# A change to a kernel

A Trainium2 kernel in raw Bass. Each change is traced through the code before it is run; then its result is given, and at the end why.

## The inputs

From the reference program:

~~~python
D_MODEL = 1024
BATCH = 1
SEQ = 1024
DEPTH = 1
DEC_BATCH = 1
DEC_SEQ = 64
PAST_LEN = 1024
CHUNK = 64
WINDOW = 128
WINDOW_CHUNKS = WINDOW // CHUNK
HEAD_DIM = 64
ATTN_HEADS = 8
KV_HEADS = 2
ATTN_GROUP = ATTN_HEADS // KV_HEADS
RET_HEADS = 8
RET_HEAD_DIM = 64
ATTN_WIDTH = ATTN_HEADS * HEAD_DIM
KV_WIDTH = KV_HEADS * HEAD_DIM
RET_WIDTH = RET_HEADS * RET_HEAD_DIM
MIX_WIDTH = ATTN_WIDTH + RET_WIDTH
IN_WIDTH = ATTN_WIDTH + 2 * KV_WIDTH + 4 * RET_WIDTH
PEER_HEADS = 8
PEER_KEYS = 128
PEER_EXPERTS = PEER_KEYS * PEER_KEYS
PEER_QDIM = 256
PEER_HALF = PEER_QDIM // 2
PEER_TOPK = 16
PEER_BLOCK = 128
EPS = 1e-6
NEG_INF = -1e30
kernel_name = "hymba_swa_retention_peer_stream_step"
_drawn_inputs = setup_inputs
def setup_inputs(seed: int = 0) -> dict:
    key = jax.random.key(seed)
    ks = jax.random.split(key, 18)
    f32 = jnp.float32
    nrm = lambda k, shape, scale: jax.random.normal(k, shape, f32) * scale
    return {
        "x_prompt": nrm(ks[0], (BATCH, SEQ, D_MODEL), 1.0),
        "x_sample": nrm(ks[1], (DEC_BATCH, DEC_SEQ, D_MODEL), 1.0),
        "cache_attn_k": nrm(ks[2], (DEPTH, DEC_BATCH, WINDOW, KV_HEADS, HEAD_DIM), 1.0),
        "cache_attn_v": nrm(ks[3], (DEPTH, DEC_BATCH, WINDOW, KV_HEADS, HEAD_DIM), 1.0),
        "state_ret": nrm(ks[4], (DEPTH, DEC_BATCH, RET_HEADS, RET_HEAD_DIM, RET_HEAD_DIM), 1.0),
        "attn_norm_g": 1.0 + nrm(ks[5], (DEPTH, D_MODEL), 0.01),
        "w_in": nrm(ks[6], (DEPTH, D_MODEL, IN_WIDTH), D_MODEL ** -0.5),
        "attn_sinks": nrm(ks[7], (DEPTH, ATTN_HEADS), 0.5),
        "ret_norm_g": 1.0 + nrm(ks[8], (DEPTH, RET_WIDTH), 0.01),
        "w_out": nrm(ks[9], (DEPTH, MIX_WIDTH, D_MODEL), MIX_WIDTH ** -0.5),
        "ffn_norm_g": 1.0 + nrm(ks[10], (DEPTH, D_MODEL), 0.01),
        "peer_w_q": nrm(ks[11], (DEPTH, D_MODEL, PEER_HEADS * PEER_QDIM), D_MODEL ** -0.5),
        "peer_sub_keys": nrm(ks[12], (DEPTH, PEER_HEADS, 2, PEER_KEYS, PEER_HALF), PEER_HALF ** -0.5),
        "peer_u": nrm(ks[13], (DEPTH, PEER_EXPERTS, D_MODEL), D_MODEL ** -0.5),
        "peer_v": nrm(ks[14], (DEPTH, PEER_EXPERTS, D_MODEL), 0.5),
        "final_norm_g": 1.0 + nrm(ks[15], (D_MODEL,), 0.01),
    }
def setup_inputs(seed=0):
    import zlib
    import numpy as np
    out = dict(_drawn_inputs(seed))
    spreads = {}
    factors = {'attn_sinks': 77.236, 'ret_norm_g': 55.908, 'final_norm_g': 187.697, 'ffn_norm_g': 20.294}
    for name, (base, spread) in spreads.items():
        noise = np.random.default_rng([zlib.crc32(name.encode()), seed]).standard_normal(out[name].shape)
        drawn = base * np.exp(spread * noise) if base else spread * noise
        out[name] = __import__('jax').numpy.asarray(drawn.astype(out[name].dtype))
    for name, factor in factors.items():
        out[name] = (out[name] * factor).astype(out[name].dtype)
    return out
~~~

## The kernel

This version passes the check below. Parts that the changes do not touch are left out, as marked.

~~~python
from contextlib import ExitStack
import numpy as np
import concourse.bass as bass
from concourse import mybir
ALU = mybir.AluOpType
ACT = mybir.ActivationFunctionType
F32 = mybir.dt.float32
I32 = mybir.dt.int32
U32 = mybir.dt.uint32
AX_X = mybir.AxisListType.X
P = 128
D = 1024
KC = D // P
CHUNK = 64
WINDOW = 128
HD = 64
HEADS = 8
KVH = 2
RH = 8
AW = HEADS * HD
KVW = KVH * HD
RW = RH * HD
IN_W = AW + 2 * KVW + 4 * RW
C_KA, C_VA = AW, AW + KVW
C_QR = AW + 2 * KVW
C_KR, C_VR, C_GT = C_QR + RW, C_QR + 2 * RW, C_QR + 3 * RW
PH = 8
NKEY = 128
TOPK = 16
HC = 2 * PH
EPS = 1e-6
SLOTS = PH * TOPK
PROMPT_BLOCKS = 8
NBLK = PROMPT_BLOCKS + 1
SAMPLE = PROMPT_BLOCKS
MASKED_DIST = 1e30 * 256
WCOLS = 256
N_IN, N_OUT, N_Q = IN_W // WCOLS, D // WCOLS, 2 * PH * 128 // WCOLS
PIECES = N_IN + N_OUT + N_Q
WRING = 3
EARLY = 8
# ... lines 42 to 50 stand in the diff
def u_slots(b):
# ... lines 52 to 68 stand in the diff
    return 2 if b == 0 else next(blocks.index(b) for blocks, _ in PHASES if b in blocks)
def sharing(b):
    return [c for c in range(b + 1) if place(c) == place(b)]
QUAD = 4
PIECE = 16
LEAD = 8
# ... lines 75 to 83 stand in the diff
    vs = [("v", v, k) for k in range(first, min(end, rows(v)))] if v is not None else []
    lead = LEAD if us else 0
    items = [("load", u, 0)] * bool(us) + us[:lead // 2]
    if vs and not first:
        items.append(("spread", v, 0))
    items += us[lead // 2:lead]
    if prev[1] is not None:
        items.append(("final", prev[1], 0))
    if not vs:
        return items + us[lead:] + [("weights", u, 0)]
    at, n = lead, len(vs) // QUAD
    for q in range(n):
# ... lines 96 to 101 stand in the diff
        items += us[at:to]
        if us and at < len(us) == to:
# ... lines 104 to 109 stand in the diff
        items = []
        for seg in segs:
            items += seg_items(prev, seg)
# ... lines 113 to 121 stand in the diff
        for kind, b, k in items:
            if kind == "u":
# ... lines 124 to 129 stand in the diff
    SPARE = 6
    def __init__(self, blocks, items):
        g = len(blocks)
        begun = blocks == PHASES[1][0]
        self.slots = len(items)
        at, self.base = 0.0, {}
# ... lines 136 to 144 left out
        for n, (kind, u, _) in enumerate(items):
# ... lines 146 to 151 left out
    def slot(self, step, n, part=0.0):
        at = self.base[step] + self.width[step] * (n - self.done.get(step, 0) + part)
        n = int(at / self.total * (self.slots - self.SPARE)) if self.slots else 0
        return max([n] + [end for start, end in self.floors if at >= start])
def shape_constants():
# ... lines 157 to 160 left out
    dist = np.where(valid, np.abs(q[:, None] - k[None, :]), MASKED_DIST).astype(np.float32)
    lg = np.log(1.0 - 2.0 ** (-5.0 - np.arange(RH))).astype(np.float32).astype(np.float64)
    scale = HD ** -0.5
    j, i = np.arange(P)[:, None], np.arange(P)[None, :]
    seen = (j // CHUNK) <= (i // CHUNK)
# ... lines 166 to 169 left out
    for h in range(RH):
        g = np.exp(lg[h])
        decay[:, h % 2, h // 2] = np.where(seen, g ** np.abs(i - j), 0.0) * scale
        half = slice(HD * (h % 2), HD * (h % 2) + HD)
        gin[half, h // 2] = g ** (np.arange(P) + 1.0)
        gout[:, 0, h] = g ** (P - 1.0 - np.arange(P)) * scale
# ... lines 176 to 186 stand in the diff
                       new_k_sample, new_v_sample, new_s_sample):
    u_table, v_table = peer_u[0], peer_v[0]
    w_views = [w[0].rearrange("(k p) n -> p k n", p=P) for w in (w_in, w_out, peer_w_q)]
# ... lines 190 to 202 left out
    with ExitStack() as ctx:
        def sb(name, shape, dt=F32):
            return ctx.enter_context(nc.sbuf_tensor(name, shape, dt))
        def sem(name):
            return ctx.enter_context(nc.semaphore(name))
# ... lines 208 to 231 stand in the diff
        proj_of, pq_of = {0: early[:, 0:IN_W]}, {0: early[:, 0:HC * P]}
        for blocks, _ in PHASES[1:]:
            for g, b in enumerate(blocks):
# ... lines 235 to 241 stand in the diff
            assert off[0] <= WORK
            return work[:, off[0] - n:off[0]]
        KW = WINDOW + P
# ... lines 245 to 256 left out
        squares = part(RW)
# ... lines 258 to 265 left out
        best_v = part(PH * TOPK).rearrange("p (h k) -> p h k", k=TOPK)
        top_i = part(HC * TOPK).bitcast(U32).rearrange("p (c k) -> p c k", k=TOPK)
        best_p = part(PH * TOPK).bitcast(U32).rearrange("p (h k) -> p h k", k=TOPK)
        pos_u = part(2 * SLOTS).bitcast(U32).rearrange("p (s n) -> p s n", s=2)
        off[0] = 0
# ... lines 271 to 284 stand in the diff
        g_stat = sb("g_stat", [P, 2, PH])
        u_idx = sb("u_idx", [P, UBUF, SLOTS], I32)
        v_idx = sb("v_idx", [P, VBUF, P], I32)
# ... lines 288 to 299 stand in the diff
        keys_in = sem("keys_in")
        x_landed = [sem(f"x_landed{g}") for g in range(3)]
        w_landed = [sem(f"w_landed{i}") for i in range(WRING)]
        x1_stored = [sem(f"x1_stored{g}") for g in range(3)]
# ... lines 304 to 309 stand in the diff
        act_step = sem("act_step")
        cleared = sem("cleared")
        keys_tr = sem("keys_tr")
# ... lines 313 to 335 left out
        first_experts = sem("first_experts")
        expert_ready = sem("expert_ready")
        expert_tr, expertT_ready = sem("expert_tr"), sem("expertT_ready")
# ... lines 339 to 344 stand in the diff
        block = ctx.enter_context(nc.Block())
        class Threader:
            def __init__(self, item):
                self.item = item
            def phase(self, n):
                blocks, _ = PHASES[n]
                self.pace, self.todo, self.at = Pace(blocks, PLAN[n]), PLAN[n], 0
            def upto(self, n):
                while self.at < min(n, len(self.todo)):
                    self.item(*self.todo[self.at])
                    self.at += 1
            def step(self, name, n, part=0.0):
                self.upto(self.pace.slot(name, n, part))
            def rest(self):
                self.upto(len(self.todo))
        class Chain:
            def __init__(self, eng, own):
                self.eng, self.own, self.count, self.last = eng, own, {}, None
            def put(self, ins, signal=None):
                signal = signal or self.own
                ins.then_inc(signal, 1)
                self.count[signal.name] = self.count.get(signal.name, 0) + 1
                self.last = (signal, self.count[signal.name])
            def settle(self):
                self.eng.wait_ge(*self.last)
# ... lines 370 to 382 stand in the diff
                b0, G = blocks[0], len(blocks)
                m = n - WRING
                if m < 0 and b0:
                    sp.wait_ge(q_done, N_Q * b0)
                elif 0 <= m < N_IN:
                    sp.wait_ge(in_done, N_IN * b0 + (m + 1) * G)
                elif N_IN <= m < N_IN + N_OUT:
                    sp.wait_ge(out_done, N_OUT * b0 + (m - N_IN + 1) * G)
                elif m >= 0:
                    sp.wait_ge(q_done, N_Q * b0 + (m - N_IN - N_OUT + 1) * G)
                sp.dma_start(wbuf[:, n % WRING], w_piece(n)).then_inc(w_landed[n % WRING], 16)
            def stream(blocks, ns):
                b0, G = blocks[0], len(blocks)
                for n in ns:
# ... lines 397 to 407 left out
                    if m == N_IN + N_OUT:
                        for g, b in enumerate(blocks):
                            th.step("norm2", g)
                            T = rows(b)
                            sp.wait_ge(x1_ready, N_OUT * b0 + (N_OUT - 1) * G + g + 1)
# ... lines 413 to 418 stand in the diff
                    sp.wait_ge(h2_ready, users[-2] + 1)
                    sp.wait_ge(x1_stored[g], 16 * (len(users) - 1))
                sp.dma_start(x_of[b][0:rows(b), :], x_rows(b)).then_inc(x_landed[g], 16)
            def store_window_and_state(b):
                T = rows(b)
                sp.wait_ge(proj_ready, N_IN * NBLK)
                for c, old, dst_p, dst_s in ((C_KA, cache_k, new_k_prompt, new_k_sample),
                                             (C_VA, cache_v, new_v_prompt, new_v_sample)):
                    dst = (dst_s if b == SAMPLE else dst_p)[0, 0].rearrange("t h d -> t (h d)")
                    sp.dma_start(dst[WINDOW - T:WINDOW, :], proj_of[b][0:T, c:c + KVW]).then_inc(side_stored, 16)
                    if b == SAMPLE:
                        sp.wait_ge(cache_in, 64)
                        sp.dma_start(dst[0:WINDOW - T, :], old[T:WINDOW, :]).then_inc(side_stored, 16)
                sp.wait_ge(state_ready, b + 1)
                dst = (new_s_sample if b == SAMPLE else new_s_prompt)[0, 0].rearrange("(a e) d f -> e d a f", e=2)
                for e in range(2):
# ... lines 435 to 441 stand in the diff
                G = len(blocks)
                if not G:
                    th.rest()
                    continue
                b0 = blocks[0]
                if b0 == 0:
                    load_x(0)
                    sp.dma_start(const[:], tables).then_inc(consts_in, 16)
                    for t, src in ((g_attn, attn_norm_g[0]), (g_ffn, ffn_norm_g[0]), (g_ret, ret_norm_g[0]),
                                   (sinks, attn_sinks[0]), (g_fin, final_norm_g)):
                        sp.dma_start(t[:], src.partition_broadcast(P)).then_inc(consts_in, 16)
                    sp.dma_start(sims[:, :, :], peer_sub_keys[0].rearrange("h c n d -> n (h c) d")
                                 ).then_inc(keys_in, 16)
                    sp.dma_start(cache_k[:], cache_attn_k[0, 0].rearrange("t h d -> t (h d)")).then_inc(cache_in, 16)
                    sp.dma_start(cache_v[:], cache_attn_v[0, 0].rearrange("t h d -> t (h d)")).then_inc(cache_in, 16)
                    old = state_ret[0, 0].rearrange("(a e) d f -> e d a f", e=2)
                    for e in range(2):
                        half = slice(HD * e, HD * e + HD)
                        sp.dma_start(state_s[half, :, :], old[e]).then_inc(cache_in, 16)
# ... lines 461 to 473 left out
                if blocks[-1] == SAMPLE:
                    th.step("peer", G - 1, 0.98)
                    sp.wait_ge(expert_ready, 2 * NBLK)
                    low, high = slice(0, 64), slice(64, 128)
                    for buf, i, cols in ((u_idx, SAMPLE % UBUF, high), (u_gate, SAMPLE % UBUF, high),
                                         (u_x, SAMPLE % UXBUF, slice(0, D))):
                        width = cols.stop - cols.start
                        sp.dma_start(buf[high, i, 0:width], buf[low, i, cols]).then_inc(sample_packed, 16)
                th.rest()
            sp.wait_ge(y_stored, 16 * NBLK)
            sp.wait_ge(side_stored, 16 * 10)
            for b in (0, PROMPT_BLOCKS - 1, SAMPLE):
                sp.wait_ge(x1_stored[place(b)], 16 * len(sharing(b)))
        @block.gpsimd
        def _(pool):
            pool.memset(spread[:], 0.0).then_inc(cleared, 1)
# ... lines 490 to 501 stand in the diff
                if kind == "u":
                    i, n = b % UBUF, u_before(b) + k
                    if b == 0 and k == 0:
                        pool.wait_ge(first_experts, 1)
                        pool.wait_ge(x1_stored[place(0)], 16)
                    if k == (SLOTS // 2 if b == 0 else 0):
                        pool.wait_ge(expert_ready, 2 * b + 1)
                        if b == SAMPLE:
                            pool.wait_ge(sample_packed, 48)
                    gather(order["u", n], u_table, u_idx[:, i, k:k + 1])
                elif kind == "v":
                    i, n, t = b % VBUF, v_before(b) + k, v_token(b, k)
                    if k == 0:
                        pool.wait_ge(expertT_ready, b + 1)
                    gather(order["v", n], v_table, v_idx[:, i, t:t + 1])
            th = Threader(item)
            for n_phase, (blocks, _) in enumerate(PHASES):
                th.phase(n_phase)
                th.rest()
        @block.scalar
        def _(act):
# ... lines 523 to 543 stand in the diff
                        act.wait_ge(sample_packed, 48)
                    if b:
                        ch.settle()
# ... lines 547 to 552 stand in the diff
                act.wait_ge(weightT_ready, v + 1)
                if n >= 2:
                    act.wait_ge(summed, (n - 1) * PIECE // QUAD)
                else:
                    act.wait_ge(cleared, 3)
# ... lines 558 to 576 stand in the diff
                if ch.last:
                    ch.settle()
                ch.put(nc.scalar.activation(junk[0:T, :], x_of[b][0:T, :], ACT.Square,
                                            accum_out=norm_s[0:T, g:g + 1]), sq)
# ... lines 581 to 584 left out
            def squares_1(blocks):
                for g, b in enumerate(blocks):
                    th.step("norm1", g)
                    act.wait_ge(x_landed[place(b)], 16 * len(sharing(b)))
# ... lines 589 to 597 left out
            def projected(blocks, pieces):
                G = len(blocks)
                for p in pieces:
                    for g, b in enumerate(blocks):
# ... lines 602 to 605 left out
                        dst, src = proj_of[b][0:T, p * WCOLS:(p + 1) * WCOLS], ps[0:T, 2 + m % 2, 0:WCOLS]
                        if p < KVH:
                            dst = proj_of[b][0:T, 0:AW].rearrange("p (j v d) -> p j v d", v=KVH, d=HD)[:, :, p, :]
                            src = src.rearrange("p (j d) -> p j d", d=HD)
                        ch.put(copy(dst, src), proj_ready)
            th = Threader(item)
            for n_phase, (blocks, _) in enumerate(PHASES):
# ... lines 613 to 631 left out
                for g, b in enumerate(blocks):
# ... lines 633 to 657 left out
                    for i in range(4):
                        act.wait_ge(probs_tr, 4 * b + i + 1)
                        src = ps[:, i, :].rearrange("p (h s q) -> p h s q", h=2, s=2)
# ... lines 661 to 693 left out
                if blocks[-1] == SAMPLE:
                    act.wait_ge(side_stored, 16 * 10)
# ... lines 696 to 724 left out
        def _(dve):
            ch = Chain(dve, vec_step)
            v_ = nc.vector
            def item(kind, b, k):
                if kind == "u":
# ... lines 730 to 735 stand in the diff
                n = u_before(u) + k
                if k == 0:
                    dve.wait_ge(ux_ready, u + 1)
                    if u:
                        dve.wait_ge(weight_ready, u)
                row = await_tile(dve, "u", n)
                ch.put(v_.tensor_tensor_reduce(out=row, in0=row, in1=ux_ps, scale=1.0, scalar=0.0,
                                               op0=ALU.mult, op1=ALU.add, accum_out=hidden[:, k:k + 1]), dots_done)
            def weights(u):
# ... lines 745 to 752 left out
                else:
                    ch.put(v_.memset(weight[:], 0.0))
                    ch.settle()
                    for half in (slice(0, 64), slice(64, 128)):
# ... lines 757 to 775 stand in the diff
                                               in1=g_fin[0:T, :], op0=ALU.mult, op1=ALU.mult), y_ready)
            def norm(b, g, sq, ms, sd, gain, out, out_sem):
                T = rows(b)
# ... lines 779 to 784 left out
                def last():
                    ch.put(v_.scalar_tensor_tensor(out=out[0:T, :], in0=x_of[b][0:T, :],
                                                   scalar=norm_s[0:T, 6 + g:7 + g], in1=gain[0:T, :],
                                                   op0=ALU.mult, op1=ALU.mult), out_sem)
# ... lines 789 to 817 left out
            for n_phase, (blocks, _) in enumerate(PHASES):
# ... lines 819 to 826 left out
                for g, b in enumerate(blocks):
# ... lines 828 to 852 left out
                    for e in range(2):
                        dve.wait_ge(ret_done, 2 * b + e + 1)
                        src = ps[0:T, e, :].rearrange("p (a i) -> p a i", i=P)[:, :, 0:T]
# ... lines 856 to 938 left out
                for g, b in enumerate(blocks):
# ... lines 940 to 952 left out
                    for h0, h1 in ((0, PH // 2), (PH // 2, PH)) if b == 0 else ((0, PH),):
# ... lines 954 to 958 left out
                        shape = [T, H, TOPK, TOPK]
# ... lines 960 to 1006 left out
                    if b >= VBUF:
                        dve.wait_ge(summed, quads_before(b - VBUF) + v_quads(b - VBUF))
                    ch.put(v_.tensor_copy(v_idx[:, b % VBUF, 0:T], ps[:, 0, 0:T]), expertT_ready)
                th.rest()
        @block.tensor
        def _(pe):
# ... lines 1013 to 1024 stand in the diff
                tiles = [await_tile(pe, "v", v_before(v) + QUAD * q + i) for i in range(QUAD)]
                for c in range(2):
                    for i, (t, tile) in enumerate(zip(tokens, tiles)):
                        j = 32 * (t // 32)
                        at = 32 * ((QUAD * q + i) % (2 * PIECE)) + 31 - t % 32
                        mm = pe.matmul(ps[j:j + 32, B_ACC + c, :], spread[:, at:at + 32],
                                       tile[:, 512 * c:512 * c + 512], start=(t % 32 == 0),
                                       stop=(t % 32 == 31), skip_group_check=True)
                mm.then_inc(summed, 1)
            def transposed(bank, T, src, count, signal, width=P):
                for c in range(count):
                    mm = pe.transpose(ps[0:width, bank, c * P:c * P + T], src(c), ident[0:T, 0:T])
                mm.then_inc(signal, 1)
# ... lines 1038 to 1056 left out
            def product(grp, name, first, p, m, b, signal):
                n, T = first + p, rows(b)
                pe.wait_ge(w_landed[n % WRING], 16 * (grp * len(range(n % WRING, PIECES, WRING)) + n // WRING + 1))
                for k in range(KC):
                    if k == KC // 2:
                        th.step(name, m, 0.5)
                    mm = pe.matmul(ps[0:T, 2 + m % 2, 0:WCOLS], act_of[b][:, k, 0:T], wbuf[:, n % WRING, k, :],
                                   start=(k == 0), stop=(k == KC - 1))
                mm.then_inc(signal, 1)
# ... lines 1066 to 1068 left out
            for n_phase, (blocks, _) in enumerate(PHASES):
# ... lines 1070 to 1090 left out
                for g, b in enumerate(blocks):
# ... lines 1092 to 1106 left out
                    for h in range(HEADS):
                        half = slice(HD * (h // 4), HD * (h // 4) + HD)
                        c = (h % 2) * KW
                        mm = pe.matmul(ps[0:T, h // 2, c + lo:c + hi], qT[half, h % 4, 0:T], kT_win[half, lo:hi],
# ... lines 1111 to 1114 left out
                    for e in range(2):
                        pe.wait_ge(scores_read, 4 * b + e + 1)
                        half = slice(HD * e, HD * e + HD)
                        for a in range(RH // 2):
                            mm = pe.matmul(ps[0:T, e, a * P:a * P + T], krT[half, a, 0:T], qrT[half, a, 0:T],
# ... lines 1120 to 1232 left out
def kernel(**inputs):
# ... lines 1234 to 1238 left out
    for name, a in feeds:
        arrays[f"in_{name}_dram"] = a
        args.append(nc.dram_tensor(f"in_{name}_dram", a.shape, mybir.dt.from_np(a.dtype), kind="ExternalInput").ap())
    for i, shape in enumerate(_OUTS):
        args.append(nc.dram_tensor(f"out_{i}_dram", shape, F32, kind="ExternalOutput").ap())
# ... lines 1244 to 1246 left out
~~~

## The check

Each version is built for the chip and then run in the instruction-level simulator with its race detector on. The run must end, and the outputs must be finite and agree with the reference within bounds. A version can fail by a data race, a semaphore race, a deadlock, NaN or inf, wrong values, a read of memory that it has not written, or a refusal by the build. The simulator fills memory that was never written with NaN and refuses most reads of bytes that still belong to an earlier tile.

## Change 1, to the kernel above

~~~diff
--- before.py
+++ after.py
@@ -42,9 +42,10 @@
 EARLY_LOADS = EARLY + 2
 UXBUF = 2
 UBUF = 4
-VBUF = 5
+VBUF = 6
+WTBUF = 6
 WORK = 6144
-RING = 14
+RING = 13
 SLOPES = [2.0 ** (-8.0 * (h + 1) / HEADS) for h in range(HEADS)]
 def rows(b):
     return CHUNK if b == SAMPLE else P
@@ -52,17 +53,19 @@
     return SLOTS // 2 if b == SAMPLE else SLOTS
 def u_before(b):
     return SLOTS * b
+DENSE = [3, 4, 5]
+V_AT = {b: i for i, b in enumerate(b for b in range(NBLK) if b not in DENSE)}
 def v_before(b):
-    return P * b
+    return P * V_AT[b]
 def v_token(b, i):
     groups = rows(b) // 32
     return 32 * (i % groups) + i // groups
 PHASES = [
     ([0], []),
     ([1, 2], [(0, None), (None, 0, 0, 64)]),
-    ([3, 4], [(1, 0, 64, 128), (2, 1)]),
-    ([5, 6], [(3, 2), (4, 3)]),
-    ([7, 8], [(5, 4), (6, 5)]),
+    ([3, 4], [(1, 0, 64, 128), (2, 1, 0, 64)]),
+    ([5, 6], [(3, 1, 64, 128), (4, 2, 0, 64)]),
+    ([7, 8], [(5, 2, 64, 128), (6, None)]),
     ([], [(7, 6), (8, 7), (None, 8)]),
 ]
 def place(b):
@@ -75,9 +78,9 @@
 def v_quads(b):
     return rows(b) // QUAD
 def quads_before(b):
-    return P * b // QUAD
+    return v_before(b) // QUAD
 def pieces_before(b):
-    return P * b // PIECE
+    return v_before(b) // PIECE
 def seg_items(prev, seg):
     (u, v), (first, end) = seg[:2], seg[2:] or (0, P)
     us = [("u", u, k) for k in range(u_slots(u))] if u is not None else []
@@ -96,6 +99,8 @@
         items += vs[QUAD * q:QUAD * q + QUAD]
         through = first // QUAD + q
         piece = through // (PIECE // QUAD) + 1
+        if through == v_quads(v) * 3 // 4:
+            items.append(("x1", v, 0))
         if through % (PIECE // QUAD) == 1 and piece * PIECE < rows(v):
             items.append(("spread", v, piece))
         to = min(len(us), lead + -(-len(us) * (q + 1) // n))
@@ -104,6 +109,38 @@
             items.append(("weights", u, 0))
         at = max(at, to)
     return items
+GROUP = 4
+GROUPS = P * len(DENSE) // GROUP
+I2 = NKEY // 2
+PAIRS = I2 // 2
+SESSIONS = [(0, 0), (0, 1), (1, 1), (1, 0)]
+DENSE_SLOTS = PAIRS * len(SESSIONS)
+def dense_items():
+    items = [(0, ("digits", 0, 0))]
+    for n, (half, _) in enumerate(SESSIONS):
+        if n % 2 == 0:
+            items += [(0, ("oh", half, g)) for g in range(2)]
+            for g in range(GROUPS):
+                items.append((1.0, ("build", half, g)))
+                if g + 2 < GROUPS:
+                    items.append((0, ("oh", half, g + 2)))
+        items += [(2.45, ("dense", n, i)) for i in range(PAIRS)]
+        if n < 3:
+            items.append((0, ("spill", n, 0)))
+    for b in DENSE:
+        items += [(0, ("x1", b, 0)), (0, ("final", b, 0))]
+    return items
+def beside(items, others):
+    share = 0.93 * sum(kind in "uv" for kind, _, _ in items) / sum(n for n, _ in others)
+    out, seen, due, at = [], 0, 0.0, 0
+    for item in items:
+        while at < len(others) and due <= seen:
+            out.append(others[at][1])
+            due += others[at][0] * share
+            at += 1
+        out.append(item)
+        seen += item[0] in "uv"
+    return out + [item for _, item in others[at:]]
 def plan():
     prev, out = (None, None), []
     for _, segs in PHASES:
@@ -113,9 +150,12 @@
             u, v = seg[:2]
             prev = (u, v if v is not None and (seg[3:] or (rows(v),))[0] >= rows(v) else None)
         out.append(items)
-    out[-1].append(("final", prev[1], 0))
+    out[-1] = beside(out[-1], dense_items()) + [("final", prev[1], 0)]
     return out
 PLAN = plan()
+ENDS = [b for items in PLAN for kind, b, _ in items if kind == "final"]
+assert ENDS == [b for items in PLAN for kind, b, _ in items if kind == "x1"] and len(ENDS) == NBLK
+END_AT = {b: n for n, b in enumerate(ENDS)}
 def gather_order():
     order = {}
     for items in PLAN:
@@ -124,6 +164,8 @@
                 order["u", u_before(b) + k] = len(order)
             elif kind == "v":
                 order["v", v_before(b) + k] = len(order)
+            elif kind == "dense":
+                order["d", b * PAIRS + k] = len(order)
     return order
 class Pace:
     NORM, PIECE, ATTN, PEER, BEGUN_PEER = 6, 3.6, 55, 105, 58
@@ -176,11 +218,11 @@
         gout[:CHUNK, 1, h] = g ** (CHUNK - 1.0 - np.arange(CHUNK)) * scale
         gblk[half, 0, h // 2] = g ** P
         gblk[half, 1, h // 2] = g ** CHUNK
-    iota = np.tile(np.arange(TOPK), (P, 1))
+    iota = np.tile(np.arange(P), (P, 1))
     parts = [dist, decay.reshape(P, -1), gin.reshape(P, -1), gout.reshape(P, -1), gblk.reshape(P, -1),
              iota, np.eye(P)]
     return np.concatenate([a.astype(np.float32) for a in parts], axis=1)
-CONST_WIDTHS = [WINDOW + P, RH * P, RH // 2 * P, 2 * RH, RH, TOPK, P]
+CONST_WIDTHS = [WINDOW + P, RH * P, RH // 2 * P, 2 * RH, RH, P, P]
 def hymba_peer_program(nc, x_prompt, x_sample, cache_attn_k, cache_attn_v, state_ret, attn_norm_g, w_in,
                        attn_sinks, ret_norm_g, w_out, ffn_norm_g, peer_w_q, peer_sub_keys, peer_u, peer_v,
                        final_norm_g, tables, y_prompt, y_sample, new_k_prompt, new_v_prompt, new_s_prompt,
@@ -208,24 +250,33 @@
         const = sb("const", [P, sum(CONST_WIDTHS)])
         ends = np.cumsum(CONST_WIDTHS).tolist()
         cv = [const[:, e - w:e] for e, w in zip(ends, CONST_WIDTHS)]
-        dist, ident, iota16 = cv[0], cv[6], cv[5]
+        dist, ident, iota, iota16 = cv[0], cv[6], cv[5], cv[5][:, 0:TOPK]
         decay = cv[1].rearrange("p (e a i) -> p e a i", e=2, a=RH // 2)
         gin = cv[2].rearrange("p (a i) -> p a i", i=P)
         gout = cv[3].rearrange("p (s h) -> p s h", s=2)
         gblk = cv[4].rearrange("p (s a) -> p s a", s=2)
-        g_attn = sb("g_attn", [P, D])
-        g_ffn = sb("g_ffn", [P, D])
+        mixing = sb("mixing", [P, I2 * P * len(DENSE) + D * len(DENSE)])
+        taken = [0]
+        def mix(n):
+            taken[0] += n
+            return mixing[:, taken[0] - n:taken[0]]
+        g_attn, g_ffn, g_ret = mix(D), mix(D), mix(RW)
+        wbuf = mix(WRING * KC * WCOLS).rearrange("p (w k n) -> p w k n", w=WRING, k=KC)
+        keysT = mix(HC * NKEY).rearrange("p (c n) -> p c n", c=HC)
+        x_in = mix(2 * D).rearrange("p (g n) -> p g n", g=2)
+        h_nat = mix(D)
+        actT = mix(2 * KC * P).rearrange("p (g k t) -> p g k t", g=2, k=KC)
+        wide = mix(2 * IN_W)
+        work = mix(WORK)
+        assert taken[0] <= I2 * P * len(DENSE) + D * len(DENSE)
+        denseW = mixing[:, 0:I2 * P * len(DENSE)].rearrange("p (i t) -> p i t", i=I2)
+        dense_sum = mixing[:, I2 * P * len(DENSE):].rearrange("p (j n) -> p j n", j=len(DENSE))
+        one1 = const[:, 0:2 * GROUP * P].rearrange("p (w t i) -> p w t i", w=2, t=GROUP)
+        one2 = const[:, 2 * GROUP * P:2 * GROUP * (P + I2)].rearrange("p (w t i) -> p w t i", w=2, t=GROUP)
         g_fin = sb("g_fin", [P, D])
-        g_ret = sb("g_ret", [P, RW])
         sinks = sb("sinks", [P, HEADS])
-        wbuf = sb("wbuf", [P, WRING, KC, WCOLS])
-        keysT = sb("keysT", [P, HC, NKEY])
         ring = sb("ring", [P, RING, D])
-        x_in = sb("x_in", [P, 2, D])
-        h_nat = sb("h_nat", [P, D])
         u_x = sb("u_x", [P, UXBUF, D])
-        actT = sb("actT", [P, 2, KC, P])
-        wide = sb("wide", [P, 2 * IN_W])
         early = ring[:, 2:5, :].rearrange("p r n -> p (r n)")
         x_of = {0: ring[:, 0, :]}
         act_of = {0: ring[:, 1, :].rearrange("p (k t) -> p k t", t=P)}
@@ -235,7 +286,6 @@
                 x_of[b], act_of[b] = x_in[:, g, :], actT[:, g]
                 proj_of[b] = wide[:, g * IN_W:(g + 1) * IN_W]
                 pq_of[b] = wide[:, g * HC * P:(g + 1) * HC * P]
-        work = sb("work", [P, WORK])
         off = [0]
         def part(n):
             off[0] += n
@@ -271,14 +321,18 @@
         cand = part(PH * TOPK * TOPK).rearrange("p (h n) -> p h n", h=PH)
         onehot = part(PH * TOPK * TOPK).rearrange("p (h k i) -> p h k i", h=PH, k=TOPK)
         junk = work[:, 0:D]
-        cache_kT = sb("cache_kT", [P, WINDOW])
-        kT_win = sb("kT_win", [P, WINDOW + P])
-        v_prev = sb("v_prev", [P, KVW])
-        cache_k = sb("cache_k", [P, KVW])
-        cache_v = sb("cache_v", [P, KVW])
-        state = sb("state", [P, RH // 2, 2 * HD])
-        state_s = sb("state_s", [P, RH // 2, HD])
-        state_p = sb("state_p", [P, RH // 2, HD])
+        carry = sb("carry", [P, 3 * RH * HD + 7 * KVW - RH * HD])
+        held = [0]
+        def keep(n):
+            held[0] += n
+            return carry[:, held[0] - n:held[0]]
+        state = keep(RH * HD).rearrange("p (a f) -> p a f", a=RH // 2)
+        state_s = keep(RH * HD // 2).rearrange("p (a f) -> p a f", a=RH // 2)
+        state_p = keep(RH * HD // 2).rearrange("p (a f) -> p a f", a=RH // 2)
+        cache_kT, kT_win, v_prev = keep(WINDOW), keep(WINDOW + P), keep(KVW)
+        cache_k, cache_v = keep(KVW), keep(KVW)
+        digit_u = carry[:, 0:2 * P * len(DENSE)].bitcast(U32).rearrange("p (s t) -> p s t", s=2)
+        digit = carry[:, 2 * P * len(DENSE):4 * P * len(DENSE)].rearrange("p (s t) -> p s t", s=2)
         stats = sb("stats", [P, 8, HEADS])
         row_max, neg_max, sink_e, den, rden, r_sum, r_var, r_std = (stats[:, i, :] for i in range(8))
         norm_s = sb("norm_s", [P, 8])
@@ -288,12 +342,12 @@
         u_gate = sb("u_gate", [P, UBUF, SLOTS])
         hidden = sb("hidden", [P, SLOTS])
         weight = sb("weight", [P, SLOTS])
-        weightT = sb("weightT", [P, P])
+        weightT = sb("weightT", [P, WTBUF, P])
         spread = sb("spread", [P, 2 * PIECE * 32 + 31])
         x1_v = sb("x1_v", [P, D])
         fin_s = sb("fin_s", [P, 4])
         ps = ctx.enter_context(nc.psum_tensor("ps", [P, 8, 512], F32))
-        B_UX, B_ACC = 4, 6
+        B_W, B_UX, B_ACC = (3, 2), 4, 6
         ux_ps = ps[:, B_UX:B_UX + 2, :].rearrange("p a n -> p (a n)")
         consts_in = sem("consts_in")
         cache_in = sem("cache_in")
@@ -304,6 +358,7 @@
         sample_packed = sem("sample_packed")
         x1_in = sem("x1_in")
         landed = [sem(f"landed{i}") for i in range(RING)]
+        landed_d = [sem(f"landed_d{i}") for i in range(RING)]
         y_stored = sem("y_stored")
         side_stored = sem("side_stored")
         vec_step = sem("vec_step")
@@ -339,6 +394,8 @@
         dots_done = sem("dots_done")
         summed = sem("summed")
         ux_ready = sem("ux_ready")
+        ones_ready, built, w_copied = sem("ones_ready"), sem("built"), sem("w_copied")
+        dense_done, spilled = sem("dense_done"), sem("spilled")
         gelu_ready, weight_ready, weight_tr, weightT_ready, spread_ready = (
             sem("gelu_ready"), sem("weight_ready"), sem("weight_tr"), sem("weightT_ready"), sem("spread_ready"))
         acc_read, fin_ms, fin_sd, y_ready = sem("acc_read"), sem("fin_ms"), sem("fin_sd"), sem("y_ready")
@@ -370,13 +427,24 @@
         following = PHASES[1][0]
         early_h = {3: 0, 6: 1}
         order = gather_order()
-        gathers = {n: kind for kind, n in order.items()}
         def await_tile(eng, kind, n):
             at = order[kind, n]
-            eng.wait_ge(landed[at % RING], 16 * (at // RING + 1))
+            eng.wait_ge(landing(at), 16 * sum((gathers[i][0] == "d") == (kind == "d")
+                                              for i in range(at % RING, at + 1, RING)))
             return ring[:, at % RING, :]
-        def nothing(*_):
-            pass
+        def landing(at):
+            return (landed_d if gathers[at][0] == "d" else landed)[at % RING]
+        def place_free(eng, at):
+            if at >= RING:
+                kind, n = gathers[at - RING]
+                if kind == "u":
+                    eng.wait_ge(dots_done, n + 1)
+                elif kind == "v":
+                    eng.wait_ge(summed, n // QUAD + 1)
+                else:
+                    eng.wait_ge(dense_done, n + 1)
+        gathers = {at: key for key, at in order.items()}
+        v_pairs = v_table.rearrange("(i n a) d -> i n a d", i=NKEY, a=2)
         @block.sync
         def _(sp):
             def load_piece(blocks, n):
@@ -413,6 +481,14 @@
                             sp.dma_start(x1_dram[b, 0:T, :], x_of[b][0:T, :]).then_inc(x1_stored[place(b)], 16)
                     th.step(name, (m - first) * G + G - 1, 0.5)
                     load_piece(blocks, n)
+            def item(kind, n, i):
+                if kind == "dense":
+                    half, cols = SESSIONS[n]
+                    at = order["d", n * PAIRS + i]
+                    place_free(sp, at)
+                    sp.dma_start(ring[:, at % RING, :].rearrange("p (a n) -> p a n", a=2),
+                                 v_pairs[:, half * PAIRS + i, :, 512 * cols:512 * cols + 512]
+                                 ).then_inc(landing(at), 16)
             def load_x(b):
                 g, users = place(b), sharing(b)
                 if len(users) > 1:
@@ -435,7 +511,7 @@
                     half = slice(HD * e, HD * e + HD)
                     src = state[half, :, half] if b == SAMPLE else state_p[half, :, :]
                     sp.dma_start(dst[e], src).then_inc(side_stored, 16)
-            th = Threader(nothing)
+            th = Threader(item)
             for n_phase, (blocks, _) in enumerate(PHASES):
                 th.phase(n_phase)
                 th.upto(1)
@@ -490,12 +566,7 @@
             pool.memset(weight[:], 0.0).then_inc(cleared, 1)
             pool.memset(state[:, :, :], 0.0).then_inc(cleared, 1)
             def gather(at, table, idx):
-                if at >= RING:
-                    kind, n = gathers[at - RING]
-                    if kind == "u":
-                        pool.wait_ge(dots_done, n + 1)
-                    else:
-                        pool.wait_ge(summed, n // QUAD + 1)
+                place_free(pool, at)
                 pool.indirect_dma_start(ring[:, at % RING, :], None, table,
                                         bass.IndirectOffsetOnAxis(ap=idx, axis=0)).then_inc(landed[at % RING], 16)
             def item(kind, b, k):
@@ -523,21 +594,28 @@
             ch = Chain(act, act_step)
             copy = nc.scalar.copy
             def item(kind, b, k):
-                if kind == "v" and k == 0:
+                if kind == "x1":
                     act.wait_ge(x1_stored[place(b)], 16 * len(sharing(b)))
-                    if b:
-                        act.wait_ge(y_stored, 16 * b)
+                    if END_AT[b]:
+                        act.wait_ge(y_stored, 16 * END_AT[b])
                     act.dma_start(x1_v[0:rows(b), :], x1_dram[b, 0:rows(b), :]).then_inc(x1_in, 16)
                 elif kind == "weights":
                     n = u_slots(b)
                     act.wait_ge(dots_done, u_before(b) + n)
                     ch.put(nc.scalar.activation(hidden[:, 0:n], hidden[:, 0:n], ACT.Gelu), gelu_ready)
                     act.wait_ge(weight_tr, b + 1)
-                    if b:
-                        act.wait_ge(spread_ready, pieces_before(b))
-                    ch.put(copy(weightT[:], ps[:, B_UX, 0:P]), weightT_ready)
+                    if b >= WTBUF:
+                        act.wait_ge(spread_ready, pieces_before(b - WTBUF) + P // PIECE)
+                    ch.put(copy(weightT[:, b % WTBUF, :], ps[:, B_UX, 0:P]), weightT_ready)
                 elif kind == "spread":
                     spread_out(b, k)
+                elif kind == "build":
+                    build(b * GROUPS + k, k)
+                elif kind == "spill" and b < 2:
+                    act.wait_ge(dense_done, PAIRS * (b + 1))
+                    cols = SESSIONS[b][1]
+                    for j in range(len(DENSE)):
+                        ch.put(copy(dense_sum[:, j, 512 * cols:512 * cols + 512], ps[:, j, :]), spilled)
                 elif kind == "load":
                     act.wait_ge(h2_ready, b + 1)
                     if b == SAMPLE:
@@ -547,6 +625,17 @@
                     ch.put(copy(ux_ps, u_x[:, b % UXBUF, :]), ux_ready)
                 elif kind == "final":
                     final(b)
+            def build(n, g):
+                if n == 0:
+                    act.wait_ge(expertT_ready, NBLK)
+                    for b in (0, PROMPT_BLOCKS - 1, SAMPLE):
+                        act.wait_ge(x1_stored[place(b)], 16 * len(sharing(b)))
+                    ch.settle()
+                if n == GROUPS:
+                    act.wait_ge(dense_done, 2 * PAIRS)
+                act.wait_ge(built, n + 1)
+                src = ps[:, B_W[n % 2], 0:GROUP * I2].rearrange("p (t i) -> p i t", t=GROUP)
+                ch.put(copy(denseW[:, :, GROUP * g:GROUP * g + GROUP], src), w_copied)
             def spread_out(v, piece):
                 n, groups = pieces_before(v) + piece, rows(v) // 32
                 runs = PIECE // groups
@@ -558,19 +647,19 @@
                 at = n % 2 * PIECE * 32
                 dst = spread[:, at:at + PIECE * 32].rearrange("p (r j c) -> p r j c", j=groups, c=32)[:, :, :, 31]
                 if v != SAMPLE:
-                    src = weightT[:].rearrange("p (j r) -> p r j", j=groups)[:, piece * runs:(piece + 1) * runs, :]
+                    src = weightT[:, v % WTBUF, :].rearrange("p (j r) -> p r j", j=groups)[:, piece * runs:(piece + 1) * runs, :]
                     ch.put(copy(dst, src), spread_ready)
                 else:
                     for half in (slice(0, 64), slice(64, 128)):
-                        src = weightT[half, half].rearrange("p (j r) -> p r j", j=groups)
+                        src = weightT[half, v % WTBUF, half].rearrange("p (j r) -> p r j", j=groups)
                         src = src[:, piece * runs:(piece + 1) * runs, :]
                         w = copy(dst[half], src)
                     ch.put(w, spread_ready)
             def final(v):
                 T = rows(v)
-                act.wait_ge(fin_ms, v + 1)
+                act.wait_ge(fin_ms, END_AT[v] + 1)
                 ch.put(nc.scalar.activation(fin_s[0:T, 2:3], fin_s[0:T, 1:2], ACT.Sqrt), fin_sd)
-                act.wait_ge(y_ready, v + 1)
+                act.wait_ge(y_ready, END_AT[v] + 1)
                 act.dma_start(y_rows(v), x1_v[0:T, :]).then_inc(y_stored, 16)
             def square_sum(b, g, ms, sd, sq):
                 T = rows(b)
@@ -730,6 +819,16 @@
                     dot(b, k)
                 elif kind == "weights":
                     weights(b)
+                elif kind == "digits":
+                    digits()
+                elif kind == "spill" and b == 2:
+                    dve.wait_ge(dense_done, PAIRS * 3)
+                    dve.wait_ge(spilled, 2 * len(DENSE))
+                    for j in range(len(DENSE)):
+                        half = dense_sum[:, j, 512:1024]
+                        ch.put(v_.tensor_tensor(half, half, ps[:, j, :], ALU.add), spilled)
+                elif kind == "oh":
+                    one_hot(b, k)
                 elif kind == "final":
                     final(b)
             def dot(u, k):
@@ -757,19 +856,53 @@
                         w = v_.tensor_tensor(weight[half, half], hidden[half, 0:64], u_gate[half, i, 0:64],
                                              ALU.mult)
                     ch.put(w, weight_ready)
+            def digits():
+                dve.wait_ge(side_stored, 16 * 10)
+                for j, b in enumerate(DENSE):
+                    cols, src = slice(P * j, P * j + P), v_idx[:, b % VBUF, :].bitcast(U32)
+                    ch.put(v_.tensor_scalar(digit_u[:, 0, cols], src, 7, None, ALU.logical_shift_right))
+                    ch.put(v_.tensor_scalar(digit_u[:, 1, cols], src, NKEY - 1, None, ALU.bitwise_and))
+                ch.settle()
+                ch.put(v_.tensor_copy(digit, digit_u))
+                ch.settle()
+                dve.wait_ge(weightT_ready, DENSE[-1] + 1)
+            def one_hot(half, g):
+                n = half * GROUPS + g
+                if n >= 2:
+                    dve.wait_ge(built, n - 1)
+                t0, shape = GROUP * g, [P, GROUP, P]
+                ch.put(v_.tensor_tensor(one1[:, n % 2], iota.unsqueeze(1).broadcast_to(shape),
+                                        digit[:, 0, t0:t0 + GROUP].unsqueeze(2).broadcast_to(shape), ALU.is_equal))
+                for i in range(GROUP):
+                    t = t0 + i
+                    w = weightT[:, DENSE[t // P] % WTBUF, t % P:t % P + 1]
+                    ch.put(v_.tensor_scalar(one2[:, n % 2, i, :], iota[:, I2 * half:I2 * half + I2],
+                                            digit[:, 1, t:t + 1], w, ALU.is_equal, ALU.mult),
+                           ones_ready if i == GROUP - 1 else None)
             def final(v):
-                T = rows(v)
-                dve.wait_ge(summed, quads_before(v) + v_quads(v))
-                dve.wait_ge(x1_in, 16 * (v + 1))
-                acc = ps[0:T, B_ACC:B_ACC + 2, :].rearrange("p a n -> p (a n)")
-                ch.put(v_.tensor_tensor(x1_v[0:T, :], x1_v[0:T, :], acc, ALU.add))
+                T, n = rows(v), END_AT[v]
+                if v in DENSE:
+                    j = DENSE.index(v)
+                    dve.wait_ge(spilled, 3 * len(DENSE))
+                    dve.wait_ge(x1_in, 16 * (n + 1))
+                    ch.put(v_.tensor_tensor(x1_v[:], x1_v[:], dense_sum[:, j, :], ALU.add))
+                    ch.settle()
+                    dve.wait_ge(dense_done, DENSE_SLOTS)
+                    ch.put(v_.tensor_tensor(x1_v[:, 0:512], x1_v[:, 0:512], ps[:, j, :], ALU.add))
+                    squares, read = dense_sum[:, j, :], None
+                else:
+                    dve.wait_ge(summed, quads_before(v) + v_quads(v))
+                    dve.wait_ge(x1_in, 16 * (n + 1))
+                    acc = ps[0:T, B_ACC:B_ACC + 2, :].rearrange("p a n -> p (a n)")
+                    ch.put(v_.tensor_tensor(x1_v[0:T, :], x1_v[0:T, :], acc, ALU.add))
+                    squares, read = acc, acc_read
                 ch.settle()
-                ch.put(v_.tensor_tensor_reduce(out=acc, in0=x1_v[0:T, :], in1=x1_v[0:T, :], scale=1.0,
+                ch.put(v_.tensor_tensor_reduce(out=squares, in0=x1_v[0:T, :], in1=x1_v[0:T, :], scale=1.0,
                                                scalar=0.0, op0=ALU.mult, op1=ALU.add,
-                                               accum_out=fin_s[0:T, 0:1]), acc_read)
+                                               accum_out=fin_s[0:T, 0:1]), read)
                 ch.settle()
                 ch.put(v_.tensor_scalar(fin_s[0:T, 1:2], fin_s[0:T, 0:1], 1.0 / D, EPS, ALU.mult, ALU.add), fin_ms)
-                dve.wait_ge(fin_sd, v + 1)
+                dve.wait_ge(fin_sd, n + 1)
                 ch.put(v_.reciprocal(fin_s[0:T, 3:4], fin_s[0:T, 2:3]))
                 ch.settle()
                 ch.put(v_.scalar_tensor_tensor(out=x1_v[0:T, :], in0=x1_v[0:T, :], scalar=fin_s[0:T, 3:4],
@@ -1013,12 +1146,41 @@
             def item(kind, b, k):
                 if kind == "v" and k % QUAD == QUAD - 1:
                     quad(b, k // QUAD)
+                elif kind == "build":
+                    build(b * GROUPS + k)
+                elif kind == "dense":
+                    dense(b, k)
                 elif kind == "weights":
                     pe.wait_ge(weight_ready, b + 1)
                     pe.transpose(ps[:, B_UX, 0:P], weight[:], ident).then_inc(weight_tr, 1)
+            def build(n):
+                if n == 0:
+                    pe.wait_ge(expertT_ready, NBLK)
+                pe.wait_ge(ones_ready, n + 1)
+                if n >= 2:
+                    pe.wait_ge(w_copied, n - 1)
+                if n == GROUPS:
+                    pe.wait_ge(spilled, 2 * len(DENSE))
+                for i in range(GROUP):
+                    mm = pe.matmul(ps[:, B_W[n % 2], i * I2:i * I2 + I2], one1[:, n % 2, i, :], one2[:, n % 2, i, :],
+                                   start=True, stop=True)
+                mm.then_inc(built, 1)
+            def dense(n, i):
+                half, _ = SESSIONS[n]
+                if i == 0:
+                    pe.wait_ge(w_copied, GROUPS * (half + 1))
+                    if n:
+                        pe.wait_ge(spilled, len(DENSE) * n)
+                tile = await_tile(pe, "d", n * PAIRS + i)
+                for a in range(2):
+                    for j in range(len(DENSE)):
+                        mm = pe.matmul(ps[:, j, :], denseW[:, 2 * i + a, P * j:P * j + P],
+                                       tile[:, 512 * a:512 * a + 512], start=(i == 0 and a == 0),
+                                       stop=(i == PAIRS - 1 and a == 1))
+                mm.then_inc(dense_done, 1)
             def quad(v, q):
-                if q == 0 and v:
-                    pe.wait_ge(acc_read, v)
+                if q == 0 and V_AT[v]:
+                    pe.wait_ge(acc_read, V_AT[v])
                 if q % (PIECE // QUAD) == 0:
                     pe.wait_ge(spread_ready, pieces_before(v) + q // (PIECE // QUAD) + 1)
                 tokens = [v_token(v, QUAD * q + i) for i in range(QUAD)]
~~~

### Trace

1. The diff, hunk by hunk.
 - Constants: VBUF 6, WTBUF 6, RING 13. `V_AT`, `DENSE=[3,4,5]` and new `PHASES` renumber the v side.
 - `seg_items` adds an "x1" item; `dense_items`, `beside`, `END_AT` and the "d" kind in `gather_order` are new.
 - iota widens from 16 to 128 columns.
 - `mixing` becomes one pool for many tensors. `denseW` and `dense_sum` overlay it, `one1`/`one2` overlay `const`, and `digit_u`/`digit` overlay `carry`.
 - weightT gets 6 slots. `B_W=(3,2)` names the build banks.
 - New semaphores: 13 `landed_d` and five others.
 - `place_free` and `landing` serve two issuers, Pool and SP.
 - ACT gains x1, build and spill; VectorE gains digits, one_hot, spill and a new `final`; TensorE gains build and dense.

2. Space. `mixing` is 64·128·3+1024·3 = 27648 words. Taken: 2560 gains, 6144 wbuf (8704), 2048 keysT (10752), 2048 x_in (12800), 1024 h_nat (13824), 2048 actT (15872), 5632 wide (21504), 6144 work (27648). The assert holds exactly. `carry` is 1920 words; the kept parts use 1792 and the digits reach 1536. `const` is 2072 words; one1 ends at 1024 and one2 at 1536, below iota at 1816. Growth in words: ring −1024, weightT +640, const +112, v_idx +128, carry +128, in all −16, so there is no new pressure.

3. Plan order. v runs 0,1,2,6,7,8, and `V_AT` gives 0..5, so `v_before(8)=640`. "x1" fires at quad 24 of 32, in the second half of a split v; for SAMPLE at quad 12. In phase 5 there are 512 u/v items and the dense weight is 192+128·2.45=505.6, so share ≈0.942. Dense work ends near seen=476. final 7 sits at 448 and x1 of 8 after 500. Both x1 and final therefore read 0,1,2,6,7,3,4,5,8, and the assert on `ENDS` holds.

4. Does the single `x1_v` survive reordering? The load waits `y_stored, 16 * END_AT[b]`: for block 3 that is 80, after five stores. VectorE waits `x1_in` 16·(n+1), and ACT waits `fin_ms` and `y_ready` at END_AT+1. All counts follow the same order.

5. Ring. Slot `at` waits for the consumer of `at-13`, by dots_done, summed or dense_done. u, v and d indices each ascend in plan order. Wait values count only items of the same class: `(gathers[i][0] == "d") == (kind == "d")`. Gathers increment `landed` and SP increments `landed_d`, so the values match. Could SP and Pool write one slot unordered? Each waits for the previous occupant's consumer, which itself waited for landing. Could the two classes share a count? No: the semaphores are separate. The Trainium skill's DMA page asks for one semaphore per in-flight slot; that is kept.

6. Does v_idx survive until phase 5? Slots 3,4,5 belong to blocks 3,4,5. Blocks 6,7,8 write 0,1,2 after `summed` of v 0,1,2. Block 8 needs all of v 2, whose second half lies in phase 4's first segment. Can that hang? That segment is about 60% of phase 4's items; VectorE's wait comes at the end of peer for g=1. By the printed widths (PEER 105, ATTN 55, 46 pieces of 3.6) peer g=1 starts near 79%, so the u 5 dots and v 2 quads should be issued already. The exact Pace lines are left out. No cycle shows.

7. weightT: slot b%6; block 6 waits `pieces_before(0)+8`, block 7 for v 1, block 8 for v 2. Slots 3–5 are untouched in phase 5, and `digits` waits weightT_ready ≥ 6. WAR and RAW close.

8. Overlay of `mixing`. ACT writes denseW first. Earlier readers: SP stores of x_in (`x1_stored` for places 2,0,1), SP stores of `wide` (side_stored 160 at line 695 on ACT in phase 4), VectorE's work area (expertT_ready 9), TensorE reads (`built`, after them in its queue) and ACT's own (`ch.settle()`). Apart from the dense work, the phase 5 items printed use ring, u_x, hidden, weight, spread and x1_v, among others, none inside `mixing`.

9. Overlay of `carry` and `const`. Digits wait side_stored 160: 4 stores for block 7 and 6 for SAMPLE, so the state DMAs are finished. cache_k and cache_v lie above 1536. Attention's reads of state, kT_win, dist and decay precede block 8's peer results, which VectorE has consumed. Some reader lines are left out, but that chain orders them.

10. one_hot and build. oh n waits built n−1, so build n−2, which read the same half, is finished; "oh" g+2 is placed after build g. TensorE waits ones_ready n+1 and w_copied n−1. First trip: oh 0, oh 1, build 0 in bank 3; build 1 in bank 2; build 95 in bank 2. For half 1, build 96 waits `spilled` 6, because bank 2 holds session 1's third sum. ACT waits dense_done 64 before rewriting denseW.

11. Operands. tensor_scalar has two fp32 [P,1] scalars, which the skill requires to share a dtype. All start at partition 0. The matmul puts 4·64=256 columns in one bank. Four `start=True` clear only bits and nothing accumulates across them, so by the PSUM page the data stays.

12. Dense. Index e=128·i1+i2; `>>7` gives i1, `&127` gives i2. Row `(i n a)` has i2=2n+a with n=32·half+i, so in-half i2=2i+a, matching `denseW[:, 2 * i + a]`. Each session accumulates in banks 0,1,2, with start only at i=0,a=0. A repeated expert in a token sums over slots in the build matmul, as needed. All 384 columns are written by 96 groups before session 0 (w_copied 96).

13. Spills. Session 0 goes to columns 0:512, session 1 to 512:1024, both by ACT. Session 2 is (1,1), added by VectorE into 512: after spilled 6. Session 3 is (1,0), left in banks and added to `x1_v[:, 0:512]` after dense_done 128. TensorE's starts wait spilled 3, 6, 9. Do two engines increment `spilled` ambiguously? VectorE waits for ACT's six before its three, so no. No reader meets TensorE in a bank: spills follow dense_done and the next session follows spills.

14. Deadlock over item order. Every wait in phase 5 points to work of an earlier phase, to an item at an earlier plan position, to another part of the same item, or to a gather within the ring. A quad spans four v plus one or two dense loads, below 13. `acc_read` counts only the sparse finals, matching `V_AT`. SP reaches its dense loads in `th.rest()` of phase 5, before the closing waits.

15. Weighing. No fault remains. The riskiest access is ACT writing denseW over the projections, weights and work area; `act.wait_ge(expertT_ready, NBLK)` with the x1_stored waits and `built` closes it. Residual doubt lies in hidden users of the ring in phase 0 and of Pace. The forecast is that it passes.

Verdict before the run: it passes the check (chance of passing: 80 in 100).

### Result

The version passed the check. It also gave the right result on a Trainium2 chip.

## Why change 1 passed

A near version failed with a data race:

~~~text
PsumBankConflict: PSUM bank conflict (core 0): Activation READ(ps) and the earlier PE WRITE(ps) both use PSUM bank 3, partitions 0-31, and nothing orders them: the earlier instruction is PE instruction #3646 and engine Activation is only synchronized with PE instructions through #3642.
Prior Instruction I-20243 :  PE Matmult out=[dt.float32@ps_set+1984:[[4096, 128], [1, 64]]] in=[dt.float32@const_set+1472:[[2072, 128], [1, 64]], dt.float32@const_set+896:[[2072, 128], [1, 128]]] start_tensor_calc=True stop_tensor_calc=True tile_size=(128, 128) tile_position=(0, 0)  update:S[built]++1
[cut]
~~~

From that version to this one (the hunks that bear on the fault; 3 others are left out):

~~~diff
--- before.py
+++ after.py
@@ -126,5 +126,5 @@
                     items.append((0, ("oh", half, g + 2)))
         items += [(2.45, ("dense", n, i)) for i in range(PAIRS)]
-        if n % 2 == 0:
+        if n < 3:
             items.append((0, ("spill", n, 0)))
     for b in DENSE:
@@ -348,5 +348,5 @@
         fin_s = sb("fin_s", [P, 4])
         ps = ctx.enter_context(nc.psum_tensor("ps", [P, 8, 512], F32))
-        B_W, B_UX, B_ACC = 3, 4, 6
+        B_W, B_UX, B_ACC = (3, 2), 4, 6
         ux_ps = ps[:, B_UX:B_UX + 2, :].rearrange("p a n -> p (a n)")
         consts_in = sem("consts_in")
@@ -608,5 +612,5 @@
                 elif kind == "build":
                     build(b * GROUPS + k, k)
-                elif kind == "spill":
+                elif kind == "spill" and b < 2:
                     act.wait_ge(dense_done, PAIRS * (b + 1))
                     cols = SESSIONS[b][1]
@@ -631,6 +635,5 @@
                     act.wait_ge(dense_done, 2 * PAIRS)
                 act.wait_ge(built, n + 1)
-                at = n % 2 * GROUP * I2
-                src = ps[:, B_W, at:at + GROUP * I2].rearrange("p (t i) -> p i t", t=GROUP)
+                src = ps[:, B_W[n % 2], 0:GROUP * I2].rearrange("p (t i) -> p i t", t=GROUP)
                 ch.put(copy(denseW[:, :, GROUP * g:GROUP * g + GROUP], src), w_copied)
             def spread_out(v, piece):
@@ -819,4 +822,10 @@
                 elif kind == "digits":
                     digits()
+                elif kind == "spill" and b == 2:
+                    dve.wait_ge(dense_done, PAIRS * 3)
+                    dve.wait_ge(spilled, 2 * len(DENSE))
+                    for j in range(len(DENSE)):
+                        half = dense_sum[:, j, 512:1024]
+                        ch.put(v_.tensor_tensor(half, half, ps[:, j, :], ALU.add), spilled)
                 elif kind == "oh":
                     one_hot(b, k)
@@ -875,5 +884,5 @@
                 if v in DENSE:
                     j = DENSE.index(v)
-                    dve.wait_ge(spilled, 2 * len(DENSE))
+                    dve.wait_ge(spilled, 3 * len(DENSE))
                     dve.wait_ge(x1_in, 16 * (n + 1))
                     ch.put(v_.tensor_tensor(x1_v[:], x1_v[:], dense_sum[:, j, :], ALU.add))
@@ -1151,7 +1160,8 @@
                 if n >= 2:
                     pe.wait_ge(w_copied, n - 1)
+                if n == GROUPS:
+                    pe.wait_ge(spilled, 2 * len(DENSE))
                 for i in range(GROUP):
-                    at = (n % 2 * GROUP + i) * I2
-                    mm = pe.matmul(ps[:, B_W, at:at + I2], one1[:, n % 2, i, :], one2[:, n % 2, i, :],
+                    mm = pe.matmul(ps[:, B_W[n % 2], i * I2:i * I2 + I2], one1[:, n % 2, i, :], one2[:, n % 2, i, :],
                                    start=True, stop=True)
                 mm.then_inc(built, 1)
@@ -1160,12 +1170,12 @@
                 if i == 0:
                     pe.wait_ge(w_copied, GROUPS * (half + 1))
-                    if n in (1, 3):
-                        pe.wait_ge(spilled, len(DENSE) * (n + 1) // 2)
+                    if n:
+                        pe.wait_ge(spilled, len(DENSE) * n)
                 tile = await_tile(pe, "d", n * PAIRS + i)
                 for a in range(2):
                     for j in range(len(DENSE)):
                         mm = pe.matmul(ps[:, j, :], denseW[:, 2 * i + a, P * j:P * j + P],
-                                       tile[:, 512 * a:512 * a + 512], start=(n != 2 and i == 0 and a == 0),
-                                       stop=(n != 1 and i == PAIRS - 1 and a == 1))
+                                       tile[:, 512 * a:512 * a + 512], start=(i == 0 and a == 0),
+                                       stop=(i == PAIRS - 1 and a == 1))
                 mm.then_inc(dense_done, 1)
             def quad(v, q):
~~~

The tightest place is the build hand-off between TensorE and ACT. TensorE starts build n after `pe.wait_ge(w_copied, n - 1)`, so builds up to n−2 have been copied while ACT may still be reading build n−1. The PSUM page decides: two engines must not touch one bank × quadrant at once, even at disjoint columns. Here `B_W = (3, 2)` puts consecutive builds in different banks.

The near version kept both halves in bank 3. The matmul named in the message, `ps_set+1984`, is bank 3, column 448: the last of four matmuls of an odd build, with a `built` increment. ACT was synchronized only through #3642, four instructions earlier. This fits the previous build's copy, likely `copy(denseW[...], src)`, whose own instruction is cut from the message.

Borrowing bank 2 has a price, since it is also the dense accumulator for j=2. The near version carried a sum across sessions 1 and 2 (`start=(n != 2 ...)`). Now each session starts fresh, ACT spills sessions 0 and 1, and VectorE adds session 2's sums. `if n == GROUPS: pe.wait_ge(spilled, 2 * len(DENSE))` keeps builds 96 onward behind the six ACT spills. Before sessions 0 and 2, `w_copied` 96 and 192 show bank 2 has been read.

The trace in hindsight. The forecast was right. Steps 10, 12 and 13 decided it: banks 3 and 2 in turn, `spilled` 6 before build 96, `w_copied` before a session, spills before the next start. Step 10 gives the banks and waits but never says that one shared bank would collide, and step 15 ranks the `mixing` overlay as riskiest instead. Step 6 rested on left-out Pace lines, and steps 8 and 9 partly on left-out reader lines. The passing check settles, for this plan, the doubts about deadlock and overlay ordering in the simulator; the chip run separately gave the right result.

To carry over. When a PSUM double buffer lets TensorE write one half while ACT reads the other, check that the halves lie in different banks, and that a borrowed bank's other sums are read out first.
